# A change to a kernel

A Trainium2 kernel in raw Bass for eight cores. Each change is traced through the code before it is run; then its result is given, and at the end why.

## The inputs

From the reference program:

~~~python
D_MODEL = 2048
BATCH = 16
SEQ = 256
DEPTH = 1
DEC_BATCH = 8
DEC_SEQ = 1024
PAST_LEN = 512
GRID_W = 64
N_HEADS = 16
N_KV_HEADS = 4
HEAD_DIM = 128
ROPE_THETA = 10000.0
Q_BLOCK = 128
N_RET_HEADS = 8
RET_KEY_DIM = 128
RET_VAL_DIM = 256
RET_CHUNK = 128
D_FF = ((8 * D_MODEL // 3 + 255) // 256) * 256
EPS = 1e-6
ATTN_Q = N_HEADS * HEAD_DIM
ATTN_KV = N_KV_HEADS * HEAD_DIM
RET_QK = N_RET_HEADS * RET_KEY_DIM
RET_V = N_RET_HEADS * RET_VAL_DIM
IN_SPLITS = (ATTN_Q, ATTN_KV, ATTN_KV, RET_QK, RET_QK, RET_V, RET_V, D_MODEL, D_MODEL)
IN_OFFSETS = tuple(sum(IN_SPLITS[:i + 1]) for i in range(len(IN_SPLITS) - 1))
N_IN = sum(IN_SPLITS)
kernel_name = 'hybrid_gqa_retention_prefix_dit_step'
def setup_inputs(seed: int = 0) -> dict:
    key = jax.random.key(seed)
    ks = jax.random.split(key, 32)
    f32 = jnp.float32
    def nrm(k, shape, scale):
        return jax.random.normal(k, shape, f32) * scale
    base_decay = jnp.log(2.0 ** (5.0 + jnp.arange(N_RET_HEADS, dtype=f32)) - 1.0)
    return {
        'x_prompt': nrm(ks[0], (BATCH, SEQ, D_MODEL), 1.0),
        'x_sample': nrm(ks[1], (DEC_BATCH, DEC_SEQ, D_MODEL), 1.0),
        'cache_attn_k': nrm(ks[2], (DEC_BATCH, DEPTH, PAST_LEN, N_KV_HEADS, HEAD_DIM), 1.0),
        'cache_attn_v': nrm(ks[3], (DEC_BATCH, DEPTH, PAST_LEN, N_KV_HEADS, HEAD_DIM), 1.0),
        'state_ret_fwd': nrm(ks[4], (DEC_BATCH, DEPTH, N_RET_HEADS, RET_KEY_DIM, RET_VAL_DIM), 0.5),
        'state_ret_bwd': nrm(ks[5], (DEC_BATCH, DEPTH, N_RET_HEADS, RET_KEY_DIM, RET_VAL_DIM), 0.5),
        'c': nrm(ks[6], (DEC_BATCH, D_MODEL), 1.0),
        'c_ctx': nrm(ks[7], (D_MODEL,), 1.0),
        'norm_attn': 1.0 + nrm(ks[8], (DEPTH, D_MODEL), 0.01),
        'norm_ffn': 1.0 + nrm(ks[9], (DEPTH, D_MODEL), 0.01),
        'w_mod': nrm(ks[10], (DEPTH, D_MODEL, 6 * D_MODEL), 0.5 * D_MODEL ** -0.5),
        'b_mod': nrm(ks[11], (DEPTH, 6 * D_MODEL), 0.01),
        'w_in': nrm(ks[12], (DEPTH, D_MODEL, N_IN), D_MODEL ** -0.5),
        'q_norm': 1.0 + nrm(ks[13], (DEPTH, HEAD_DIM), 0.01),
        'k_norm': 1.0 + nrm(ks[14], (DEPTH, HEAD_DIM), 0.01),
        'ret_decay_fwd': base_decay[None, :] + nrm(ks[15], (DEPTH, N_RET_HEADS), 0.01),
        'ret_decay_bwd': base_decay[None, :] + nrm(ks[16], (DEPTH, N_RET_HEADS), 0.01),
        'ret_norm': 1.0 + nrm(ks[17], (DEPTH, RET_V), 0.01),
        'w_branch_attn': nrm(ks[18], (DEPTH, ATTN_Q, D_MODEL), ATTN_Q ** -0.5),
        'w_branch_ret': nrm(ks[19], (DEPTH, RET_V, D_MODEL), RET_V ** -0.5),
        'w_out': nrm(ks[20], (DEPTH, D_MODEL, D_MODEL), D_MODEL ** -0.5),
        'w_ffn_gate': nrm(ks[21], (DEPTH, D_MODEL, D_FF), D_MODEL ** -0.5),
        'w_ffn_up': nrm(ks[22], (DEPTH, D_MODEL, D_FF), D_MODEL ** -0.5),
        'w_ffn_down': nrm(ks[23], (DEPTH, D_FF, D_MODEL), D_FF ** -0.5),
        'final_norm': 1.0 + nrm(ks[24], (D_MODEL,), 0.01),
    }
~~~

## The kernel

This version passes the check below. Parts that the changes do not touch are left out, as marked.

~~~python
import math
import bisect
from contextlib import ExitStack
import numpy as np
import concourse.bass as bass
import concourse.mybir as mybir
# ... lines 7 to 12 stand in the diff
DFF = 5632
NIN = 13312
EPS = 1e-6
NTOK = 1536
NSLOT = 4
STOP = 99
SLOTE = 4096
# ... lines 20 to 26 stand in the diff
    t += [(0, 16, 5120 + 256 * i, 256) for i in range(32)]
    return t
def w_in_index(c0):
# ... lines 30 to 33 left out
    return 28 + (c0 - 5120) // 256
TILES = {
    "w_mod": [(0, 16, 256 * i, 256) for i in range(48)],
# ... lines 37 to 46 stand in the diff
    for (_, nk, _, nc_) in TILES[name]:
        offs.append(o)
        o += 128 * nk * nc_
    return offs, o
def pack_weight(name, W):
    W = np.asarray(W, dtype=np.float32)
    offs, total = tile_offsets(name)
    out = np.empty((total,), np.float32)
    for (r0, nk, c0, nc_), o in zip(TILES[name], offs):
        blk = W[r0:r0 + nk * 128, c0:c0 + nc_].reshape(nk, 128, nc_).transpose(1, 0, 2)
        out[o:o + 128 * nk * nc_] = blk.reshape(-1)
    return out
class Buf:
    __slots__ = ("name", "last_w", "readers", "excl", "by_eng")
    def __init__(self, name="", excl=False):
        self.name = name
        self.last_w = None
        self.readers = []
        self.excl = excl
        self.by_eng = {}
# ... lines 67 to 74 left out
        self.last = None
class Op:
    __slots__ = ("eng", "fn", "deps", "signal", "cnt", "dsem", "dval", "is_dma", "epoch", "idx", "cdep")
    def __init__(self, eng, fn, epoch, idx):
# ... lines 79 to 84 left out
        self.dsem = None
# ... lines 86 to 98 left out
class Kern:
    ENGS = ("pe", "act", "dve", "pool", "sp")
    def __init__(self, nc, stack):
# ... lines 102 to 104 left out
        self.sem = {e: stack.enter_context(nc.semaphore("s_" + e)) for e in self.ENGS}
# ... lines 106 to 118 left out
    def dsem(self, name, group=False, exempt=False):
        d = DSem(self.stack.enter_context(self.nc.semaphore("d_" + name)), name, group, exempt)
        self.dsems.append(d)
        return d
    def _adddep(self, op, d):
# ... lines 124 to 131 left out
        if d.is_dma:
            if op.is_dma and d.dsem is op.dsem and d.dsem.group:
# ... lines 134 to 177 left out
    def dma(self, queue, fn, dsem, reads=(), writes=(), is_out=False, bar=False):
# ... lines 179 to 181 left out
        o.dsem = dsem
        dsem.n += 1
        o.dval = 16 * dsem.n
        dsem.last = o
# ... lines 186 to 190 left out
    def flush(self):
# ... lines 192 to 198 left out
        for e in self.ENGS:
            h = self.h[e]
            known = self.known[e]
            for o in self.pending[e]:
                need = {}
                for d in o.deps:
                    if d.is_dma:
                        key, val = d.dsem.h, (16 * d.dsem.n if d.dsem.group else d.dval)
# ... lines 207 to 216 left out
                if o.is_dma:
                    ins.then_inc(o.dsem.h, 16)
# ... lines 219 to 221 left out
    def barrier(self):
        fin = {}
        for e in ("pe", "act", "dve", "pool"):
            o = self.lastop[e]
            if o is not None and not o.is_dma and o.epoch == self.epoch:
                o.signal = True
                fin[e] = o
        self.finals[self.epoch] = fin
        deps = list(fin.values())
        for d in self.dsems:
            if not d.exempt and d.last is not None:
                deps.append(d.last)
        self.flush()
        self.epoch += 1
        self.bar_deps = deps
        self.bar_pending = {"pe", "act", "dve", "sp"}
    def finish(self):
# ... lines 239 to 241 left out
        for o in self.out_dmas:
            if fin.get(o.dsem.h, 0) < o.dval:
                fin[o.dsem.h] = o.dval
        for key, val in fin.items():
            h.wait_ge(key, val)
def build():
    nc = bass.Bass("TRN2", target_bir_lowering=False)
    def din(name, shape):
        return nc.dram_tensor(name, list(shape), F32, kind="ExternalInput").ap()
    def dout(name, shape):
        return nc.dram_tensor(name, list(shape), F32, kind="ExternalOutput").ap()
    x_d = din("x", [NTOK, D])
# ... lines 254 to 258 left out
    ctab_d = din("ctab", [128, NCT])
# ... lines 260 to 264 left out
    def wt(nm, idx):
        (_, nk, _, nc_) = TILES[nm][idx]
        o = woffs[nm][idx]
# ... lines 268 to 273 stand in the diff
    nsf_d = dout("nsf", [2, 8, 128, 256])
    nsb_d = dout("nsb", [2, 8, 128, 256])
    with ExitStack() as st0:
        K = Kern(nc, st0)
        uniq = [0]
        def sbt(st, name, shape, dt):
            uniq[0] += 1
            return st.enter_context(nc.sbuf_tensor(f"sb_{name}_{uniq[0]}", list(shape), dt))
        def MM(out, lhsT, rhs, start, stop, reads, writes):
            K.op("pe", lambda: nc.tensor.matmul(out, lhsT=lhsT, rhs=rhs, start=start, stop=stop), reads, writes)
        def TRP(out, in_, ident, reads, writes):
            K.op("pe", lambda: nc.tensor.transpose(out, in_, ident), reads, writes)
        def ACT(out, in_, func, reads, writes, scale=1.0, bias=0.0, accum_out=None):
            if accum_out is None:
                K.op("act", lambda: nc.scalar.activation(out=out, in_=in_, func=func, bias=bias, scale=scale), reads, writes)
            else:
                K.op("act", lambda: nc.scalar.activation(out=out, in_=in_, func=func, bias=bias, scale=scale, accum_out=accum_out), reads, writes)
        def TS(out, in0, s1, s2, op0, op1, reads, writes):
            if s2 is None:
                K.op("dve", lambda: nc.vector.tensor_scalar(out=out, in0=in0, scalar1=s1, scalar2=None, op0=op0), reads, writes)
            else:
                K.op("dve", lambda: nc.vector.tensor_scalar(out=out, in0=in0, scalar1=s1, scalar2=s2, op0=op0, op1=op1), reads, writes)
        def TT(out, in0, in1, op, reads, writes):
            K.op("dve", lambda: nc.vector.tensor_tensor(out=out, in0=in0, in1=in1, op=op), reads, writes)
        def STT(out, in0, scalar, in1, op0, op1, reads, writes):
            K.op("dve", lambda: nc.vector.scalar_tensor_tensor(out=out, in0=in0, scalar=scalar, in1=in1, op0=op0, op1=op1), reads, writes)
        def CPV(out, in_, reads, writes):
            K.op("dve", lambda: nc.vector.tensor_copy(out=out, in_=in_), reads, writes)
        def CPA(out, in_, reads, writes):
            K.op("act", lambda: nc.scalar.copy(out=out, in_=in_), reads, writes)
# ... lines 304 to 310 stand in the diff
        sct = sbt(st0, "sct", [128, 16, 2], BF16)
# ... lines 312 to 324 stand in the diff
        cb = Buf("const")
        csem = K.dsem("const", group=True)
# ... lines 327 to 338 stand in the diff
                i = rot["mm"] % 4
            elif group == "mm2":
                i = (0, 1, 5)[rot["mm2"] % 3]
            elif group == "bo":
                i = 2 + rot["bo"] % 2
            elif group == "aux":
                i = 4 + rot["aux"] % 2
            else:
                i = 6 + rot["tr"] % 2
            rot[group] += 1
            return pbk[i], pbb[i]
        def wload(parts):
            s = rot["w"] % NSLOT
            rot["w"] += 1
            for src, off in parts:
                ne = src.shape[1]
                DMA("pool", wsl[s][:, off:off + ne], src, wsem[s], [], [wbuf[s]])
            return wsl[s], wbuf[s]
        def wview(slot, off, nk, ncol):
            return slot[:, off:off + nk * ncol].rearrange("p (k n) -> p k n", k=nk)
# ... lines 359 to 365 stand in the diff
        if STOP <= -5:
            K.finish()
# ... lines 368 to 383 left out
        mb2 = Buf("mod2")
        modq = list(range(48 if STOP >= 0 else 0))
        def mod_step(n=1, bk_=None):
            for _ in range(n):
# ... lines 388 to 390 left out
                slot, wb = wload([(wt("w_mod", cblk), 0)])
                wv = wview(slot, 0, 16, 256)
# ... lines 393 to 402 left out
        def mod_flush():
            mod_step(len(modq))
            if not gsf_done[0]:
# ... lines 406 to 411 stand in the diff
                return
            k_ = min(n, 16 - (48 - len(modq)))
# ... lines 414 to 419 left out
        def col(t3, j, w):
            return t3[:, j, w:w + 1]
# ... lines 422 to 430 left out
        for seg in SEGS:
            if STOP < 1 or (STOP < 5 and seg["name"] == "P"):
                continue
            tok0, ntok, w, latent = seg["tok0"], seg["ntok"], seg["w"], seg["latent"]
# ... lines 435 to 441 stand in the diff
                with ExitStack() as st1:
                    xsl = [sbt(st1, f"xsl{i}", [128, D], F32) for i in range(2)]
                    xn = [sbt(st1, f"xn{i}", [128, D], BF16) for i in range(2)]
# ... lines 445 to 450 left out
                    def p1_A(t):
                        s = t % 2
                        DMA("sp", xsl[s][:], x_d[tok0 + t * 128: tok0 + (t + 1) * 128, :], xsem[s], [], [xb[s]])
# ... lines 454 to 485 left out
                K.barrier()
# ... lines 487 to 494 left out
                def acc_fm(bk, bkb, ncols, lhs_fn, rhs_fn, nk, reads_fn):
                    for k in range(nk):
                        MM(bk[:, 0:ncols], lhs_fn(k), rhs_fn(k), k == 0, k == nk - 1, reads_fn(k), [bkb])
                with ExitStack() as st2:
                  if STOP >= 2:
# ... lines 500 to 506 left out
                      t1_ = [sbt(st2, f"t1{i}", [128, 512], F32) for i in range(2)]
                      t2_ = [sbt(st2, f"t2{i}", [128, 512], F32) for i in range(2)]
                      nrm_i = [0]
# ... lines 510 to 515 stand in the diff
                          vout = sbt(st2, "vout", [128, 4, 512], F32)
                      kTb = [[Buf() for _ in range(12)] for _ in range(4)]
                      vb = [[Buf() for _ in range(2)] for _ in range(12)]
# ... lines 519 to 521 left out
                      rdb = [Buf(), Buf()]
                      pTb = [Buf() for _ in range(3)]
                      cksem = cvsem
                      def qk_norm_A(bk, bkb, normcol):
# ... lines 526 to 528 left out
                          sqt, rst, knt = sqt_[pi], rst_[pi], knt_[pi]
                          sqb, rsb, knb = sqb_[pi], rsb_[pi], knb_[pi]
# ... lines 531 to 536 left out
                      def qk_norm_B(pi, dst, dstbufs, tokc0, is_k_out=None):
                          n = 512
                          knt, t1, t2 = knt_[pi], t1_[pi], t2_[pi]
                          knb, t1b, t2b = knb_[pi], t1b_[pi], t2b_[pi]
# ... lines 541 to 548 stand in the diff
                              if is_k_out is not None:
                                  g = is_k_out
                                  tb_, tbb = bank("tr")
# ... lines 552 to 597 left out
                      if not latent:
                          DMA("sp", nk_d.rearrange("(t p) c -> p t c", p=128), kout[:], osem, [koutb], [], is_out=True)
# ... lines 600 to 611 left out
                      if not latent:
                          DMA("sp", nv_d.rearrange("(t p) c -> p t c", p=128), vout[:], osem, [voutb], [], is_out=True)
                      if latent:
                          DMA("pool", vall[:, 8:12, :], cv_d.rearrange("(c p) n -> p c n", p=128), cksem, [],
                              [vb[8 + c][jj] for c in range(4) for jj in range(2)], bar=True)
                          for c in range(4):
                              DMA("sp", cks[:], ck_d[c * 128:(c + 1) * 128, :], xsem[0], [], [ckb])
# ... lines 619 to 645 left out
                      def q_attn(g, j):
                          if True:
# ... lines 648 to 661 left out
                              for idx in range(len(steps)):
                                  hl, q0, qn, i, kc, nkc, un = steps[idx]
                                  if idx + 2 < len(steps):
                                      emit_st(idx + 2)
                                  ob, obb = obanks[un % 2]
# ... lines 667 to 671 left out
                                  MM(db[:, 0:qn], onesb[:], p_[:, 0:qn], i == 0, i == nkc - 1, [cb, pTb[idx % 3]], [dbb])
                                  if i == nkc - 1:
                                      head = 4 * g + hl
# ... lines 675 to 682 stand in the diff
                      q_proj_chain(*qtiles[0])
                      for qi_, (g, j) in enumerate(qtiles):
# ... lines 685 to 687 left out
                K.barrier()
                with ExitStack() as st3:
                  if STOP >= 3:
                      def two(name, shape, dt):
                          return [sbt(st3, f"{name}{i}", shape, dt) for i in range(2)]
# ... lines 693 to 705 left out
                      Sfb = sbt(st3, "Sfb", [128, 8, 256], BF16)
                      Sbb = sbt(st3, "Sbb", [128, 8, 256], BF16)
# ... lines 708 to 713 stand in the diff
                          if n is None:
                              return [Buf(), Buf()]
                          return [[Buf() for _ in range(n)] for _ in range(2)]
# ... lines 717 to 719 left out
                      sgb = [[[Buf() for _ in range(2)] for _ in range(2)] for _ in range(2)]
# ... lines 721 to 793 left out
                      def chain_gen(h):
                          pp = h % 2
                          for si, (c0, ncs) in enumerate(seg["seqs"]):
                              Sf, Sfx = S32[2 * si], S32b[2 * si]
                              Sb_, Sbx = S32[2 * si + 1], S32b[2 * si + 1]
                              if latent:
                                  DMA("sp", Sf[:], sf_d[h, :, :], ssem[2 * si], [], [Sfx])
                                  DMA("sp", Sb_[:], sb_d[h, :, :], ssem[2 * si + 1], [], [Sbx])
# ... lines 802 to 819 left out
                              if not latent:
                                  DMA("sp", nsf_d[si, h, :, :], Sf[:], ssem[2 * si], [Sfx], [], is_out=True)
                                  DMA("sp", nsb_d[si, h, :, :], Sb_[:], ssem[2 * si + 1], [Sbx], [], is_out=True)
# ... lines 823 to 851 left out
                          def tailB_fn(cp):
                              tb_, tbb = bank("tr")
                              tpv = tb_[:].bitcast(BF16)
                              for e2 in range(2):
                                  for e in range(2):
                                      TRP(tpv[:, (2 * e2 + e) * 128:(2 * e2 + e + 1) * 128], ont[e2][:, e * 128:(e + 1) * 128], identb[:],
                                          [onb[e2], cb], [tbb])
# ... lines 859 to 867 stand in the diff
                              nxt_ = head_fn(cp + 1) if cp + 1 < ncp else None
                              tailA_fn(cur, cp)
                              yield
# ... lines 871 to 876 stand in the diff
                      for h in range(8):
                          nxt = proj_gen(h + 1) if h + 1 < 8 else None
                          for _ in chain_gen(h):
# ... lines 880 to 882 left out
                          if nxt is not None:
# ... lines 884 to 1047 stand in the diff
def _const_table():
    ct = np.zeros((128, NCT), np.float32)
# ... lines 1050 to 1081 left out
def kernel(x_prompt, x_sample, cache_attn_k, cache_attn_v, state_ret_fwd, state_ret_bwd, c, c_ctx,
# ... lines 1083 to 1085 left out
    x_prompt, x_sample = f(x_prompt), f(x_sample)
    ctab = _const_table()
# ... lines 1088 to 1094 stand in the diff
        "w_u": pack_weight("w_u", w_ffn_up[0]), "w_d": pack_weight("w_d", w_ffn_down[0]),
    }
# ... lines 1097 to 1139 left out
~~~

## The check

Each version is built for the chip and then run in the instruction-level simulator with its race detector on. The run must end, and the outputs must be finite and agree with the reference within bounds. A version can fail by a data race, a semaphore race, a deadlock, NaN or inf, wrong values, a read of memory that it has not written, or a refusal by the build. The simulator fills memory that was never written with NaN and refuses most reads of bytes that still belong to an earlier tile.

## Change 1, to the kernel above

~~~diff
--- before.py
+++ after.py
@@ -7,6 +7,7 @@
 from concourse.bass_utils import run_bass_kernel_spmd
 F32 = mybir.dt.float32
 BF16 = mybir.dt.bfloat16
+I32 = mybir.dt.int32
 AF = mybir.ActivationFunctionType
 ALU = mybir.AluOpType
 D = 2048
@@ -20,7 +21,6 @@
 PC_BMOD, PC_NA, PC_NF, PC_FN, PC_RN, PC_C, PC_CC, PC_QN, PC_KN, PC_DF, PC_DB, NPC = 0, 96, 112, 128, 144, 160, 176, 192, 193, 194, 202, 210
 CT_ID, CT_RM, CT_DF, CT_MF, CT_DB, CT_MB, CT_I2, CT_XF, CT_XB, CT_ZF, CT_ZB, CT_COS, CT_SIN, NCT = (
     0, 128, 256, 384, 512, 640, 768, 896, 1024, 1152, 1153, 1154, 2178, 3202)
-FFN_GROUPS = [(0, 5), (5, 5), (10, 4), (14, 4), (18, 4)]
 def _w_in_tiles():
     t = [(0, 16, 256 * i, 256) for i in range(12)]
     t += [(0, 16, 3072 + 128 * i, 128) for i in range(16)]
@@ -37,10 +37,10 @@
     "w_in": _w_in_tiles(),
     "w_ba": [(0, 16, 256 * i, 256) for i in range(8)],
     "w_br": [(0, 16, 256 * i, 256) for i in range(8)],
-    "w_out": [(0, 16, 256 * i, 256) for i in range(8)],
+    "w_out": [(1024 * kc, 8, 512 * n, 512) for n in range(4) for kc in range(2)],
     "w_g": [(0, 16, 256 * i, 256) for i in range(22)],
     "w_u": [(0, 16, 256 * i, 256) for i in range(22)],
-    "w_d": [(256 * tl0, 2 * ntl, 256 * cgo, 256) for (tl0, ntl) in FFN_GROUPS for cgo in range(8)],
+    "w_d": [(1024 * kc, 8 if kc < 5 else 4, 512 * n, 512) for n in range(4) for kc in range(6)],
 }
 def tile_offsets(name):
     offs, o = [], 0
@@ -268,6 +268,10 @@
         return wflat[nm][o:o + 128 * nk * nc_].rearrange("(p e) -> p e", p=128)
     def win_t(c0):
         return wt("w_in", w_in_index(c0))
+    fnr_d = din("fnr", [D])
+    oas_d = nc.dram_tensor("oas", [16, 128, NTOK], BF16, kind="Internal").ap()
+    ors_d = nc.dram_tensor("ors", [16, 128, NTOK], BF16, kind="Internal").ap()
+    grow_d = nc.dram_tensor("grow", [4, D], F32, kind="Internal").ap()
     y_d = dout("y", [NTOK, D])
     nk_d = dout("nk", [512, 512])
     nv_d = dout("nv", [512, 512])
@@ -304,7 +308,7 @@
         def DMA(queue, out, in_, dsem, reads, writes, is_out=False, bar=False):
             eng = nc.sync if queue == "sp" else nc.gpsimd
             K.dma(queue, lambda: eng.dma_start(out=out, in_=in_), dsem, reads, writes, is_out=is_out, bar=bar)
-        ctab = sbt(st0, "ctab", [128, NCT], F32)
+        ctab = sbt(st0, "ctab", [128, CT_COS], F32)
         pcol = sbt(st0, "pcol", [128, NPC], F32)
         identb = sbt(st0, "identb", [128, 128], BF16)
         onesb = sbt(st0, "onesb", [128, 128], BF16)
@@ -312,13 +316,13 @@
         modt = sbt(st0, "modt", [128, 96, 2], F32)
         gsa = sbt(st0, "gsa", [128, 16, 2], F32)
         gsf = sbt(st0, "gsf", [128, 16, 2], F32)
+        gT = sbt(st0, "gT", [64, 128], F32)
+        gstage = sbt(st0, "gstage", [128, 4, 16], F32)
         lg = sbt(st0, "lg", [128, 16], F32)
         gch = sbt(st0, "gch", [128, 16], F32)
         zt = sbt(st0, "zt", [128, 16], F32)
         tmp16 = sbt(st0, "tmp16", [128, 16], F32)
         wsl = [sbt(st0, f"wsl{i}", [128, SLOTE], BF16) for i in range(NSLOT)]
-        oaT = sbt(st0, "oaT", [128, 16, 1024], BF16)
-        orT = sbt(st0, "orT", [128, 16, 1024], BF16)
         pbk = [st0.enter_context(nc.psum_tensor(f"pbk{i}", [128, 512], F32)) for i in range(8)]
         pbb = [Buf(f"pbk{i}", excl=True) for i in range(8)]
         ident = ctab[:, CT_ID:CT_ID + 128]
@@ -327,12 +331,20 @@
         mb = Buf("mod")
         wbuf = [Buf(f"w{i}") for i in range(NSLOT)]
         wsem = [K.dsem(f"w{i}", exempt=True) for i in range(NSLOT)]
-        oab = [[Buf() for _ in range(2)] for _ in range(16)]
-        orb = [[Buf() for _ in range(8)] for _ in range(16)]
+        oasb = [[Buf() for _ in range(3)] for _ in range(16)]
+        orsb = [[Buf() for _ in range(3)] for _ in range(16)]
+        growb = Buf()
+        oaS = [sbt(st0, f"oaS{i}", [128, 512], BF16) for i in range(2)]
+        oaSb = [Buf(), Buf()]
+        spsem = [K.dsem(f"sp{i}") for i in range(4)]
+        ldsem = [K.dsem("ldo"), K.dsem("ldr")]
+        grsem = K.dsem("grow")
+        bcsem = [K.dsem("bc0"), K.dsem("bc1")]
         osem = K.dsem("out")
         xsem = [K.dsem("x0"), K.dsem("x1")]
         ssem = [K.dsem(f"st{i}") for i in range(4)]
         cvsem = K.dsem("cv")
+        csnsem = K.dsem("csn")
         rot = {"mm": 0, "aux": 0, "tr": 0, "w": 0, "mm2": 0, "bo": 0}
         def bank(group):
             if group == "mm":
@@ -359,7 +371,7 @@
         def rstd_from(dst, src, n, reads, writes):
             ACT(dst, src, AF.Ln, reads, writes, scale=1.0 / n, bias=EPS)
             ACT(dst, dst, AF.Exp, writes, writes, scale=-0.5)
-        DMA("sp", ctab[:], ctab_d[:, :], csem, [], [cb])
+        DMA("sp", ctab[:], ctab_d[:, 0:CT_COS], csem, [], [cb])
         DMA("sp", pcol[:], pcols_d[:, :], csem, [], [cb])
         K.op("dve", lambda: nc.vector.memset(onesb[:], 1.0), [], [cb])
         CPA(identb[:], ident, [cb], [cb])
@@ -406,6 +418,14 @@
                 gsf_done[0] = True
                 for w in range(2):
                     STT(gsf[:, :, w], modt[:, 64:80, w], 1.0, pcol[:, PC_NF:PC_NF + 16], ALU.add, ALU.mult, [mb2, cb], [mb2])
+                for w in range(2):
+                    for gi, c0 in ((0, 32), (1, 80)):
+                        gsrc = gstage[:, 2 * w + gi, :]
+                        TS(gsrc, modt[:, c0:c0 + 16, w], 0.5 if gi == 0 else 1.0, None, ALU.mult, None, [mb2], [mb2])
+                tb_, tbb = bank("tr")
+                TRP(tb_[0:64, 0:128], gstage[:].rearrange("p g k -> p (g k)"), ident, [mb2, cb], [tbb])
+                CPV(gT[:], tb_[0:64, 0:128], [tbb], [mb2])
+                DMA("sp", grow_d.rearrange("g (k p) -> (g k) p", p=128), gT[:], grsem, [mb2], [growb])
         gsa_done = [False]
         def mod_first(n):
             if gsa_done[0]:
@@ -435,7 +455,7 @@
             ntile = ntok // 128
             nblk = ntok // 512
             with ExitStack() as stS:
-                hT = sbt(stS, "hT", [128, 16, 1024], BF16)
+                hT = sbt(stS, "hT", [128, 16, ntok], BF16)
                 hTb = [[Buf() for _ in range(16)] for _ in range(8)]
                 def hreads(k, nb):
                     return [hTb[4 * nb + i][k] for i in range(4)]
@@ -510,6 +530,9 @@
                       pT = [sbt(st2, f"pT{i}", [128, 512], BF16) for i in range(3)]
                       rdt = [sbt(st2, f"rdt{i}", [128, 512], F32) for i in range(2)]
                       if latent:
+                          csn = sbt(st2, "csn", [128, 2, 1024], F32)
+                          csb = Buf()
+                          DMA("sp", csn[:], ctab_d[:, CT_COS:CT_COS + 2048].rearrange("p (a t) -> p a t", a=2), csnsem, [], [csb], bar=True)
                           cks = sbt(st2, "cks", [128, 512], F32)
                       else:
                           kout = sbt(st2, "kout", [128, 4, 512], F32)
@@ -541,8 +564,8 @@
                           if latent:
                               ab2, abb2 = bank("aux")
                               MM(ab2[:, 0:n], ctab[:, CT_RM:CT_RM + 128], knt[:], True, True, [knb, cb], [abb2])
-                              TT(t1[:], knt[:], ctab[:, CT_COS + tokc0:CT_COS + tokc0 + n], ALU.mult, [knb, cb], [t1b])
-                              TT(t2[:], ab2[:, 0:n], ctab[:, CT_SIN + tokc0:CT_SIN + tokc0 + n], ALU.mult, [abb2, cb], [t2b])
+                              TT(t1[:], knt[:], csn[:, 0, tokc0:tokc0 + n], ALU.mult, [knb, csb], [t1b])
+                              TT(t2[:], ab2[:, 0:n], csn[:, 1, tokc0:tokc0 + n], ALU.mult, [abb2, csb], [t2b])
                               TT(dst, t1[:], t2[:], ALU.add, [t1b, t2b], dstbufs)
                           else:
                               CPA(dst, knt[:], [knb], dstbufs)
@@ -675,8 +698,10 @@
                                       rd_ = rdt[un % 2]
                                       K.op("dve", lambda db=db, qn=qn, rd_=rd_: nc.vector.reciprocal(out=rd_[:, 0:qn], in_=db[:, 0:qn]),
                                            [dbb], [rdb[un % 2]])
-                                      TT(oaT[:, head, q0:q0 + qn], ob[:, 0:qn], rd_[:, 0:qn], ALU.mult, [obb, rdb[un % 2]],
-                                         [oab[head][q0 // 512]])
+                                      os_, osb = oaS[un % 2], oaSb[un % 2]
+                                      TT(os_[:, 0:qn], ob[:, 0:qn], rd_[:, 0:qn], ALU.mult, [obb, rdb[un % 2]], [osb])
+                                      DMA("sp", oas_d[head, :, tok0 + q0:tok0 + q0 + qn], os_[:, 0:qn], spsem[un % 2], [osb],
+                                          [oasb[head][(tok0 + q0) // 512]])
                               if latent:
                                   mod_step(1)
                       qtiles = [(g, j) for g in range(4) for j in range(2)]
@@ -708,6 +733,8 @@
                       S32 = [sbt(st3, f"S32_{i}", [128, 256], F32) for i in range(4)]
                       sc = [sbt(st3, f"sc{i}", [128, 512], BF16) for i in range(2)]
                       ont = [sbt(st3, f"ont{i}", [128, 256], BF16) for i in range(2)]
+                      orS = two("orS", [128, 2, 1024], BF16)
+                      orSb = [Buf(), Buf()]
                       st6 = sbt(st3, "st6", [128, 2, 6], F32)
                       mv = sbt(st3, "mv", [128, 2, 4], F32)
                       def twob(n=None):
@@ -859,9 +886,9 @@
                               for e2 in range(2):
                                   c = cp * 2 + e2
                                   for e in range(2):
-                                      STT(orT[:, 2 * h + e, c * 128:(c + 1) * 128], tpv[:, (2 * e2 + e) * 128:(2 * e2 + e + 1) * 128],
+                                      STT(orS[pp][:, e, c * 128:(c + 1) * 128], tpv[:, (2 * e2 + e) * 128:(2 * e2 + e + 1) * 128],
                                           pcol[:, PC_RN + 2 * h + e:PC_RN + 2 * h + e + 1], sgT[pp][:, e, c * 128:(c + 1) * 128],
-                                          ALU.mult, ALU.mult, [tbb, cb, sgb[pp][e][c // 4]], [orb[2 * h + e][c]])
+                                          ALU.mult, ALU.mult, [tbb, cb, sgb[pp][e][c // 4]], [orSb[pp]])
                           ncp = nchunk // 2
                           cur = head_fn(0)
                           for cp in range(ncp):
@@ -871,6 +898,9 @@
                               tailB_fn(cp)
                               yield
                               cur = nxt_
+                          for e in range(2):
+                              DMA("sp", ors_d[2 * h + e, :, tok0:tok0 + ntok], orS[pp][:, e, 0:ntok], spsem[2 + pp], [orSb[pp]],
+                                  [orsb[2 * h + e][(tok0 + i * 512) // 512] for i in range(nblk)])
                       g0 = proj_gen(0)
                       for _ in g0:
                           pass
@@ -884,164 +914,153 @@
                               for _ in nxt:
                                   pass
                 K.barrier()
-            with ExitStack() as st4:
-              if STOP >= 4:
-                  xT = sbt(st4, "xT", [128, 16, 512], F32)
-                  hB = sbt(st4, "hB", [128, 16, 512], BF16)
-                  mT = sbt(st4, "mT", [128, 16, 512], BF16)
-                  iot = [sbt(st4, f"iot{i}", [128, D], F32) for i in range(2)]
-                  tA = sbt(st4, "tA", [128, 2, 512], F32)
-                  sgu = [sbt(st4, f"sgu{i}", [128, 2, 512], BF16) for i in range(2)]
-                  sga, sgr = sgu[0], sgu[1]
-                  rs4 = sbt(st4, "rs4", [128, 512], F32)
-                  tmpf2 = [sbt(st4, f"tmpf{i}", [128, 512], F32) for i in range(2)]
-                  tB = tmpf2[0]
-                  sq4 = [sbt(st4, f"sq4_{i}", [128, 512], BF16) for i in range(2)]
-                  xTb = [Buf() for _ in range(16)]
-                  hBb = [Buf() for _ in range(16)]
-                  mTb = [Buf() for _ in range(16)]
-                  iob = [Buf(), Buf()]
-                  rsb4 = Buf()
-                  tmpb2 = [Buf(), Buf()]
-                  tBb = tmpb2[0]
-                  tAb = [Buf(), Buf()]
-                  sgub = [Buf(), Buf()]
-                  sgab, sgrb = sgub[0], sgub[1]
-                  sq4b = [Buf(), Buf()]
-                  sqi = [0]
-                  ioi = [0]
-                  def sumsq_sq(j):
-                      s = sqi[0] % 2
-                      sqi[0] += 1
-                      ACT(sq4[s][:], xT[:, j, :], AF.Square, [xTb[j]], [sq4b[s]])
-                      return s
-                  def sumsq_mm(s, first, last, ssbk, ssbb):
-                      MM(ssbk[:], onesb[:], sq4[s][:], first, last, [sq4b[s], cb], [ssbb])
-                  def sumsq_chunk(j, first, last, ssbk, ssbb):
-                      sumsq_mm(sumsq_sq(j), first, last, ssbk, ssbb)
-                  mod_flush()
-                  for tb in range(nblk):
-                      t0 = tok0 + tb * 512
-                      l0 = tb * 512
-                      for t in range(4):
-                          s = ioi[0] % 2
-                          ioi[0] += 1
-                          DMA("sp", iot[s][:], x_d[t0 + t * 128: t0 + (t + 1) * 128, :], xsem[s], [], [iob[s]])
-                          for k4 in range(4):
-                              tb_, tbb = bank("tr")
-                              for kk in range(4):
-                                  k = k4 * 4 + kk
-                                  TRP(tb_[:, kk * 128:(kk + 1) * 128], iot[s][:, k * 128:(k + 1) * 128], ident, [iob[s], cb], [tbb])
-                              dst = xT[:, k4 * 4:(k4 + 1) * 4, t * 128:(t + 1) * 128]
-                              src = tb_[:].rearrange("p (k t) -> p k t", k=4)
-                              if k4 % 2 == 0:
-                                  CPA(dst, src, [tbb], [xTb[k4 * 4 + i] for i in range(4)])
-                              else:
-                                  CPV(dst, src, [tbb], [xTb[k4 * 4 + i] for i in range(4)])
-                      ssbk, ssbb = pbk[5], pbb[5]
-                      for j in range(16):
-                          sumsq_chunk(j, j == 0, j == 15, ssbk, ssbb)
-                      rstd_from(rs4[:], ssbk[:], D, [ssbb], [rsb4])
-                      for j in range(16):
-                          STT(tmpf2[j % 2][:], xT[:, j, :], col(gsa, j, w), rs4[:], ALU.mult, ALU.mult, [xTb[j], mb, rsb4], [tmpb2[j % 2]])
-                          ACT(hB[:, j, :], tmpf2[j % 2][:], AF.Identity, [tmpb2[j % 2], mb], [hBb[j]], bias=col(modt, j, w))
-                      for cg in range(8):
-                          slot, wb = wload([(win_t(9216 + 256 * cg), 0)])
+                with ExitStack() as st4:
+                      reg = sbt(st4, "reg", [128, 44, 512], BF16)
+                      mT = sbt(st4, "mT", [128, 16, 512], BF16)
+                      x1 = sbt(st4, "x1", [128, 4, D], F32)
+                      bc = [sbt(st4, f"bc{i}", [128, D], F32) for i in range(2)]
+                      xnn = [sbt(st4, f"xnn{i}", [128, D], BF16) for i in range(2)]
+                      sga = sbt(st4, "sga", [128, 2, 512], F32)
+                      sgr = sbt(st4, "sgr", [128, 2, 512], F32)
+                      sgu = sga[:].rearrange("p a b -> p (a b)").bitcast(BF16).rearrange("p (a b c) -> p a b c", a=2, b=2)
+                      tA = sbt(st4, "tA", [128, 2, 512], F32)
+                      tB = [sbt(st4, f"tB{i}", [128, 512], F32) for i in range(2)]
+                      st = sbt(st4, "st", [128, 4, 8], F32)
+                      sti = sbt(st4, "sti", [128, 4, 2], I32)
+                      regb = [Buf() for _ in range(44)]
+                      mTb = [Buf() for _ in range(16)]
+                      x1b = [[Buf() for _ in range(4)] for _ in range(4)]
+                      bcb = [Buf(), Buf()]
+                      xnb4 = [Buf(), Buf()]
+                      sgab, sgrb, tAb, tBb = ([Buf(), Buf()] for _ in range(4))
+                      stb4 = [Buf() for _ in range(4)]
+                      rotB = [0]
+                      def tmpf():
+                          i = rotB[0] % 2
+                          rotB[0] += 1
+                          return tB[i], tBb[i]
+                      def rsqrt(t):
+                          b = [stb4[t]]
+                          x_, h_, y_, u_ = (st[:, t, i:i + 1] for i in (4, 5, 6, 7))
+                          TT(st[:, t, 4:6], st[:, t, 0:2], st[:, t, 2:4], ALU.add, b, b)
+                          TT(x_, st[:, t, 4:5], st[:, t, 5:6], ALU.add, b, b)
+                          TS(x_, x_, 1.0 / D, EPS, ALU.mult, ALU.add, b, b)
+                          TS(h_, x_, -0.5, None, ALU.mult, None, b, b)
+                          TS(sti[:, t, 0:1], x_.bitcast(I32), 1, None, ALU.arith_shift_right, None, b, b)
+                          TS(y_.bitcast(I32), sti[:, t, 0:1], -1.0, 1597463007.0, ALU.mult, ALU.add, b, b)
+                          for _ in range(3):
+                              TT(u_, y_, y_, ALU.mult, b, b)
+                              TS(u_, u_, h_, 1.5, ALU.mult, ALU.add, b, b)
+                              TT(y_, y_, u_, ALU.mult, b, b)
+                          return y_
+                      def sumsq(t, n):
+                          ACT(xnn[t % 2][:, n * 512:(n + 1) * 512], x1[:, t, n * 512:(n + 1) * 512], AF.Square, [x1b[t][n]],
+                              [stb4[t], xnb4[t % 2]], accum_out=st[:, t, n:n + 1])
+                      def gate(cg, e, ho, dst, dstb, slot, wb, tb):
                           wv = wview(slot, 0, 16, 256)
-                          for e in range(2):
-                              bk, bkb = bank("mm")
-                              acc_fm(bk, bkb, 512, lambda k: wv[:, k, e * 128:(e + 1) * 128], lambda k: hB[:, k, :], 16, lambda k: [wb, hBb[k]])
-                              ACT(sga[:, e, :], bk[:], AF.Sigmoid, [bkb], [sgab])
-                          slot, wb = wload([(win_t(11264 + 256 * cg), 0)])
-                          wv = wview(slot, 0, 16, 256)
-                          for e in range(2):
-                              bk, bkb = bank("mm")
-                              acc_fm(bk, bkb, 512, lambda k: wv[:, k, e * 128:(e + 1) * 128], lambda k: hB[:, k, :], 16, lambda k: [wb, hBb[k]])
-                              ACT(sgr[:, e, :], bk[:], AF.Sigmoid, [bkb], [sgrb])
-                          slot, wb = wload([(wt("w_ba", cg), 0)])
-                          wv = wview(slot, 0, 16, 256)
-                          for e in range(2):
-                              bk, bkb = bank("mm")
-                              acc_fm(bk, bkb, 512, lambda k: wv[:, k, e * 128:(e + 1) * 128], lambda k: oaT[:, k, l0:l0 + 512], 16,
-                                     lambda k: [wb, oab[k][tb]])
-                              TT(tA[:, e, :], bk[:], sga[:, e, :], ALU.mult, [bkb, sgab], [tAb[e]])
-                          slot, wb = wload([(wt("w_br", cg), 0)])
-                          wv = wview(slot, 0, 16, 256)
-                          for e in range(2):
-                              bk, bkb = bank("mm")
-                              acc_fm(bk, bkb, 512, lambda k: wv[:, k, e * 128:(e + 1) * 128], lambda k: orT[:, k, l0:l0 + 512], 16,
-                                     lambda k: [wb] + [orb[k][4 * tb + i] for i in range(4)])
-                              TT(tB[:], bk[:], sgr[:, e, :], ALU.mult, [bkb, sgrb], [tBb])
-                              TT(mT[:, 2 * cg + e, :], tA[:, e, :], tB[:], ALU.add, [tAb[e], tBb], [mTb[2 * cg + e]])
-                      pend = None
-                      for cg in range(8):
-                          slot, wb = wload([(wt("w_out", cg), 0)])
-                          wv = wview(slot, 0, 16, 256)
-                          for e in range(2):
-                              j = 2 * cg + e
-                              bk, bkb = bank("mm")
-                              acc_fm(bk, bkb, 512, lambda k: wv[:, k, e * 128:(e + 1) * 128], lambda k: mT[:, k, :], 16, lambda k: [wb, mTb[k]])
-                              if pend is not None:
-                                  sumsq_mm(pend[0], pend[1] == 0, False, ssbk, ssbb)
-                              STT(xT[:, j, :], bk[:], col(modt, 32 + j, w), xT[:, j, :], ALU.mult, ALU.add, [bkb, mb2, xTb[j]], [xTb[j]])
-                              pend = (sumsq_sq(j), j)
-                      sumsq_mm(pend[0], False, True, ssbk, ssbb)
-                      rstd_from(rs4[:], ssbk[:], D, [ssbb], [rsb4])
-                      for j in range(16):
-                          STT(tmpf2[j % 2][:], xT[:, j, :], col(gsf, j, w), rs4[:], ALU.mult, ALU.mult, [xTb[j], mb2, rsb4], [tmpb2[j % 2]])
-                          ACT(hB[:, j, :], tmpf2[j % 2][:], AF.Identity, [tmpb2[j % 2], mb2], [hBb[j]], bias=col(modt, 48 + j, w))
-                      for gi, (tl0, ntl) in enumerate(FFN_GROUPS):
-                          nch = 2 * ntl
-                          for ti in range(ntl):
-                              c0 = 256 * (tl0 + ti)
-                              slot, wb = wload([(wt("w_g", tl0 + ti), 0)])
+                          bk, bkb = bank("mm")
+                          acc_fm(bk, bkb, 512, lambda k: wv[:, k, e * 128:(e + 1) * 128], lambda k: hT[:, k, tb * 512:(tb + 1) * 512], 16,
+                                 lambda k: [wb] + hreads(k, tb))
+                          ACT(dst[:, e, :], bk[:], AF.Tanh, [bkb], [dstb[e]], scale=0.5)
+                      mod_flush()
+                      fnb_src = fnr_d.partition_broadcast(128)
+                      for tb in range(nblk):
+                          t0 = tok0 + tb * 512
+                          blk = t0 // 512
+                          for t in range(4):
+                              DMA("sp", x1[:, t, :], x_d[t0 + t * 128: t0 + (t + 1) * 128, :], xsem[t % 2], [], x1b[t])
+                          DMA("sp", reg[:, 0:16, :], oas_d[:, :, t0:t0 + 512].rearrange("k p t -> p k t"), ldsem[0],
+                              [oasb[k][blk] for k in range(16)], regb[0:16])
+                          DMA("sp", reg[:, 16:32, :], ors_d[:, :, t0:t0 + 512].rearrange("k p t -> p k t"), ldsem[1],
+                              [orsb[k][blk] for k in range(16)], regb[16:32])
+                          DMA("sp", bc[0][:], grow_d[2 * w, :].partition_broadcast(128), bcsem[0], [growb], [bcb[0]])
+                          DMA("sp", bc[1][:], grow_d[2 * w + 1, :].partition_broadcast(128), bcsem[1], [growb], [bcb[1]])
+                          for cg in range(8):
+                              slot, wb = wload([(win_t(9216 + 256 * cg), 0)])
+                              for e in range(2):
+                                  gate(cg, e, 0, sga, sgab, slot, wb, tb)
+                              slot, wb = wload([(win_t(11264 + 256 * cg), 0)])
+                              for e in range(2):
+                                  gate(cg, e, 1, sgr, sgrb, slot, wb, tb)
+                              for src, r0 in (("w_ba", 0), ("w_br", 16)):
+                                  slot, wb = wload([(wt(src, cg), 0)])
+                                  wv = wview(slot, 0, 16, 256)
+                                  for e in range(2):
+                                      bk, bkb = bank("mm")
+                                      acc_fm(bk, bkb, 512, lambda k: wv[:, k, e * 128:(e + 1) * 128], lambda k: reg[:, r0 + k, :], 16,
+                                             lambda k: [wb, regb[r0 + k]])
+                                      if r0 == 0:
+                                          STT(tA[:, e, :], sga[:, e, :], 1.0, bk[:], ALU.add, ALU.mult, [bkb, sgab[e]], [tAb[e]])
+                                      else:
+                                          tb2, tb2b = tmpf()
+                                          STT(tb2[:], sgr[:, e, :], 1.0, bk[:], ALU.add, ALU.mult, [bkb, sgrb[e]], [tb2b])
+                                          TT(mT[:, 2 * cg + e, :], tA[:, e, :], tb2[:], ALU.add, [tAb[e], tb2b], [mTb[2 * cg + e]])
+                          for n in range(4):
+                              ns = slice(n * 512, (n + 1) * 512)
+                              ws = [wload([(wt("w_out", 2 * n + kc), 0)]) for kc in range(2)]
+                              wvs = [wview(s_, 0, 8, 512) for s_, _ in ws]
+                              for t in range(4):
+                                  bk, bkb = bank("mm")
+                                  acc_fm(bk, bkb, 512, lambda k: mT[:, k, t * 128:(t + 1) * 128], lambda k: wvs[k // 8][:, k % 8, :], 16,
+                                         lambda k: [ws[k // 8][1], mTb[k]])
+                                  tb2, tb2b = tmpf()
+                                  TT(tb2[:], bk[:], bc[0][:, ns], ALU.mult, [bkb, bcb[0]], [tb2b])
+                                  TT(x1[:, t, ns], x1[:, t, ns], tb2[:], ALU.add, [x1b[t][n], tb2b], [x1b[t][n]])
+                                  sumsq(t, n)
+                          DMA("sp", bc[0][:], fnb_src, bcsem[0], [], [bcb[0]])
+                          for t in range(4):
+                              y_ = rsqrt(t)
+                              TS(xnn[t % 2][:], x1[:, t, :], y_, None, ALU.mult, None, x1b[t] + [stb4[t]], [xnb4[t % 2]])
+                              for k8 in range(2):
+                                  tb_, tbb = bank("tr")
+                                  tpv = tb_[:].bitcast(BF16)
+                                  for kk in range(8):
+                                      k = k8 * 8 + kk
+                                      TRP(tpv[:, kk * 128:(kk + 1) * 128], xnn[t % 2][:, k * 128:(k + 1) * 128], identb[:], [xnb4[t % 2], cb], [tbb])
+                                  for kk in range(8):
+                                      k = k8 * 8 + kk
+                                      dst = mT[:, k, t * 128:(t + 1) * 128]
+                                      src = tpv[:, kk * 128:(kk + 1) * 128]
+                                      if k8 == 0:
+                                          ACT(dst, src, AF.Identity, [tbb, mb2], [mTb[k]], scale=col(gsf, k, w), bias=col(modt, 48 + k, w))
+                                      else:
+                                          TS(dst, src, col(gsf, k, w), col(modt, 48 + k, w), ALU.mult, ALU.add, [tbb, mb2], [mTb[k]])
+                          for ti in range(22):
+                              slot, wb = wload([(wt("w_g", ti), 0)])
                               wv = wview(slot, 0, 16, 256)
-                              su = sgu[ti % 2]
+                              su = sgu[:, ti % 2]
                               for e in range(2):
                                   bk, bkb = bank("mm")
-                                  acc_fm(bk, bkb, 512, lambda k: wv[:, k, e * 128:(e + 1) * 128], lambda k: hB[:, k, :], 16, lambda k: [wb, hBb[k]])
-                                  ACT(su[:, e, :], bk[:], AF.Silu, [bkb], [sgub[ti % 2]])
-                              slot, wb = wload([(wt("w_u", tl0 + ti), 0)])
+                                  acc_fm(bk, bkb, 512, lambda k: wv[:, k, e * 128:(e + 1) * 128], lambda k: mT[:, k, :], 16, lambda k: [wb, mTb[k]])
+                                  ACT(su[:, e, :], bk[:], AF.Silu, [bkb], [sgab[ti % 2]])
+                              slot, wb = wload([(wt("w_u", ti), 0)])
                               wv = wview(slot, 0, 16, 256)
                               for e in range(2):
                                   ci = 2 * ti + e
                                   bk, bkb = bank("mm")
-                                  acc_fm(bk, bkb, 512, lambda k: wv[:, k, e * 128:(e + 1) * 128], lambda k: hB[:, k, :], 16, lambda k: [wb, hBb[k]])
-                                  TT(mT[:, ci, :], bk[:], su[:, e, :], ALU.mult, [bkb, sgub[ti % 2]], [mTb[ci]])
-                          r0 = 256 * tl0
-                          lastg = gi == len(FFN_GROUPS) - 1
-                          pend = None
-                          for cgo in range(8):
-                              slot, wb = wload([(wt("w_d", 8 * gi + cgo), 0)])
-                              wv = wview(slot, 0, nch, 256)
-                              for e in range(2):
-                                  j = 2 * cgo + e
-                                  bk, bkb = bank("mm")
-                                  acc_fm(bk, bkb, 512, lambda k: wv[:, k, e * 128:(e + 1) * 128], lambda k: mT[:, k, :], nch, lambda k: [wb, mTb[k]])
-                                  if pend is not None:
-                                      sumsq_mm(pend[0], pend[1] == 0, False, ssbk, ssbb)
-                                  STT(xT[:, j, :], bk[:], col(modt, 80 + j, w), xT[:, j, :], ALU.mult, ALU.add, [bkb, mb2, xTb[j]], [xTb[j]])
-                                  if lastg:
-                                      pend = (sumsq_sq(j), j)
-                          if lastg:
-                              sumsq_mm(pend[0], False, True, ssbk, ssbb)
-                      rstd_from(rs4[:], ssbk[:], D, [ssbb], [rsb4])
-                      for j in range(16):
-                          STT(xT[:, j, :], xT[:, j, :], pcol[:, PC_FN + j:PC_FN + j + 1], rs4[:], ALU.mult, ALU.mult, [xTb[j], cb, rsb4], [xTb[j]])
-                      for t in range(4):
-                          s = ioi[0] % 2
-                          ioi[0] += 1
-                          for j4 in range(4):
-                              tb_, tbb = bank("tr")
-                              for jj in range(4):
-                                  j = j4 * 4 + jj
-                                  TRP(tb_[:, jj * 128:(jj + 1) * 128], xT[:, j, t * 128:(t + 1) * 128], ident, [xTb[j], cb], [tbb])
-                              if j4 % 2 == 0:
-                                  CPA(iot[s][:, j4 * 512:(j4 + 1) * 512], tb_[:], [tbb], [iob[s]])
-                              else:
-                                  CPV(iot[s][:, j4 * 512:(j4 + 1) * 512], tb_[:], [tbb], [iob[s]])
-                          DMA("sp", y_d[t0 + t * 128: t0 + (t + 1) * 128, :], iot[s][:], xsem[s], [iob[s]], [], is_out=True)
-            K.barrier()
+                                  acc_fm(bk, bkb, 512, lambda k: wv[:, k, e * 128:(e + 1) * 128], lambda k: mT[:, k, :], 16, lambda k: [wb, mTb[k]])
+                                  TT(reg[:, ci, :], bk[:], su[:, e, :], ALU.mult, [bkb, sgab[ti % 2]], [regb[ci]])
+                          for n in range(4):
+                              ns = slice(n * 512, (n + 1) * 512)
+                              bks = [(pbk[4 * (n % 2) + t], pbb[4 * (n % 2) + t]) for t in range(4)]
+                              for kc in range(6):
+                                  nk = 8 if kc < 5 else 4
+                                  slot, wb = wload([(wt("w_d", 6 * n + kc), 0)])
+                                  wv = wview(slot, 0, nk, 512)
+                                  for t in range(4):
+                                      for kk in range(nk):
+                                          k = 8 * kc + kk
+                                          MM(bks[t][0][:], reg[:, k, t * 128:(t + 1) * 128], wv[:, kk, :], k == 0, k == 43, [wb, regb[k]], [bks[t][1]])
+                              for t in range(4):
+                                  tb2, tb2b = tmpf()
+                                  TT(tb2[:], bks[t][0][:], bc[1][:, ns], ALU.mult, [bks[t][1], bcb[1]], [tb2b])
+                                  TT(x1[:, t, ns], x1[:, t, ns], tb2[:], ALU.add, [x1b[t][n], tb2b], [x1b[t][n]])
+                                  sumsq(t, n)
+                          for t in range(4):
+                              y_ = rsqrt(t)
+                              STT(x1[:, t, :], x1[:, t, :], y_, bc[0][:], ALU.mult, ALU.mult, x1b[t] + [stb4[t], bcb[0]], x1b[t])
+                              DMA("sp", y_d[t0 + t * 128: t0 + (t + 1) * 128, :], x1[:, t, :], xsem[t % 2], x1b[t], [], is_out=True)
+                      K.barrier()
         K.finish()
         print(f"[kernel] ops={K.nops} waits={K.nwait}", flush=True)
     return nc
@@ -1088,7 +1107,7 @@
     def cols(v):
         return np.asarray(v, np.float32).reshape(-1, 128).T
     shared = {
-        "ctab": ctab,
+        "ctab": ctab, "fnr": f(final_norm),
         "w_mod": pack_weight("w_mod", w_mod[0]), "w_in": pack_weight("w_in", w_in[0]),
         "w_ba": pack_weight("w_ba", w_branch_attn[0]), "w_br": pack_weight("w_br", w_branch_ret[0]),
         "w_out": pack_weight("w_out", w_out[0]), "w_g": pack_weight("w_g", w_ffn_gate[0]),
~~~

### Trace

1. Hunks in order.
   - `I32` is added and `FFN_GROUPS` removed. `w_out` and `w_d` are repacked in 512-column tiles.
   - New DRAM: `fnr`, `oas`, `ors`, `grow`. `ctab` is cut to `CT_COS` columns.
   - `gT` and `gstage` are added; `oaT` and `orT` go. New: `oaS`, `spsem`, `ldsem`, `grsem`, `bcsem`, `csnsem`.
   - `mod_flush` now writes the gate rows. `hT` is sized by `ntok`. `csn` holds cos and sin.
   - Attention output spills to `oas` and retention output to `ors`.
   - Phase 4 is rewritten token-major inside `stS`, with `reg`, `x1`, `bc`, an integer-seeded rsqrt and `xsem[t % 2]`.

2. Weight tiles. `w_out` has n outside and kc inside, so `2 * n + kc` is right. `w_d` index `6 * n + kc` has 5*8+4 = 44 row chunks, matching `k == 43`. The largest tile is 8*512 = 4096 elements, exactly `SLOTE`. Two `w_out` slots are live at once, out of four.

3. Space in phase 4, bytes per partition.
   - st0: ctab 4616, pcol 840, identb and onesb 512, sct 64, modt 768, gsa and gsf 256, gT 512, gstage 256, four small tiles 256, wsl 32768, oaS 2048. Sum 42896.
   - hT at 1024 tokens: 32768.
   - st4: reg 45056, mT 16384, x1 32768, bc 16384, xnn 8192, sga, sgr, tA and tB 16384, st and sti 160. Sum 135328.
   - Total 210992, against about 212,800 usable (the Trainium skill gives about 208 KiB).
   - The passing version printed 48272 + 65536 + 98304 = 212112, so unseen st0 tiles are at most about 700 bytes and still fit. Unseen `stS` tiles cannot be counted. Phases 2 and 3 lose 65536 and gain 8192 each.

4. Gate rows. Does `grow_d[2 * w]` hold the right vector? `gstage[:, 2 * w + gi, :]` takes modt 32:48 times 0.5, or 80:96. The transpose puts (g k) on 64 partitions, and the store follows through `mb2`. The 0.5 pays for `Tanh(scale=0.5)` plus 1.0, which is twice the sigmoid. Loads of `bc` read `growb`, so they follow the store.

5. cos/sin. `csn` reads 2048 columns from 1154, and sin begins at 2178 = 1154+1024. Its readers list `csb`. The load is on sp with `bar=True`, and sp is in `bar_pending`, so reuse of phase 1 bytes is covered.

6. `oas` spill. For un = 0 and un = 2 both use `oaS[0]` and `spsem[0]`. The TT of un 2 writes `oaSb[0]`, whose reader is the DMA of un 0, so the second DMA cannot be in flight beside the first. Distinct waits on `spsem[0]` therefore stay ordered.

7. `ors` spill. Per head two DMAs (e = 0, 1) go out on `spsem[2 + pp]` together. Is a partial count ever waited for? The next writer of `orS[pp]` depends on both readers, hence the pair's full count. The reload depends on all 16 `orsb[k][blk]`, hence the last count. No printed consumer takes only e = 0, so this sharing does not hurt.

8. rsqrt. Input is the sum of four partials: st[4:6] = [0:2]+[2:4], then their sum. The shift runs on an int32 view. The seed `-1.0 * i + 1597463007.0` passes through fp32 and loses about 64 units near 1.07e9, which three Newton steps absorb. `h_` is fp32 [P,1], legal with an immediate 1.5. `stb4[t]` chains all of it.

9. PSUM and aliases. `sgu` views 1024 fp32 as 2x2x512 bf16; half `ti % 2` occupies exactly `sga[:, ti % 2, :]`, guarded by `sgab[ti % 2]`. The bf16 transposes fill 8*128 = 1024 columns of one bank. The down projection uses banks 0-3 then 4-7, through `pbb`, which also covers the tr banks 6 and 7. `hT` replaces the recomputed `hB`, read through `hreads(k, tb)`.

10. `x1` loads: `DMA("sp", x1[:, t, :], ..., xsem[t % 2], [], x1b[t])` for t = 0..3. Take base V on `xsem[0]`. t = 0 gets `dval` V+16 and t = 2 gets V+32; t = 1 and 3 do the same on `xsem[1]`. What orders t = 2 behind t = 0? They write different Bufs (`x1b[0]`, `x1b[2]`), read none, and the destinations differ. In the old phase 4 `iot[s]` had two buffers for two semaphores, so a write-after-read dependency separated the uses; that is gone.

11. Who waits on the lower value? In the w_out loop at n = 0, t = 0, `TT(x1[:, t, ns], x1[:, t, ns], tb2[:], ...)` reads `x1b[0][0]`, whose writer is the t = 0 load. `flush` uses `16 * d.dsem.n if d.dsem.group else d.dval`; `xsem` is not a group, so the wait is V+16. If both loads are still in flight at this wait, increments of t = 2 can help meet V+16. The Trainium skill's DMA page describes just this: two DMAs sharing a semaphore let the lower wait pass before the first has landed, and one queue does not order completion.

12. The same shape at the end of a block: y stores for t = 0 and t = 2 share `xsem[0]`, and the next tb's load of `x1[:, 0, :]` waits on the t = 0 store only.

13. Could the wrapper chain DMAs on one semaphore? Inside `dma`, lines 179-181 and 186-190 are left out. The printed part only counts `dsem.n`, sets `dval` and stores `dsem.last`, whose one printed use is `barrier`. The printed group exception in `_adddep` skips deps rather than adding any. On printed lines no chain exists.

14. Queue cycles. SP reloads `bc[0]` after its w_out readers, and those need only earlier SP work. Reg reloads wait on earlier down matmuls. No cycle is found.

15. Ranking. Space, tile indices, gate algebra and spills close. The x1 loads in step 10 leave a non-final wait on a semaphore that two DMAs raise, present in every block and first met in w_out at t = 0. The forecast is a semaphore race; the remaining doubt is an unseen chaining line in `dma`.

Verdict before the run: it fails with a semaphore race (chance of passing: 30 in 100).

### Result

The version failed with a semaphore race.

~~~text
SemaphoreRace: SP (I-22297) waits for semaphore $120 d_x0 >= 176, which can be met by SP (I-22290) (incremented it to 176) and also by SP (I-22294) (incremented it to 192): on hardware the wait may pass after either.
~~~

## Trying a fix

Step 12 found it: with the latent segment first, `d_x0` >= 176 is block 0's t = 0 `y_d` store, 192 its t = 2 store, and SP waits for the next x1 load. Step 10's loads share a semaphore the same way. One semaphore per t separates both.

~~~diff
--- before.py
+++ after.py
@@ -342,5 +342,5 @@
         bcsem = [K.dsem("bc0"), K.dsem("bc1")]
         osem = K.dsem("out")
-        xsem = [K.dsem("x0"), K.dsem("x1")]
+        xsem = [K.dsem(f"x{i}") for i in range(4)]
         ssem = [K.dsem(f"st{i}") for i in range(4)]
         cvsem = K.dsem("cv")
@@ -969,5 +969,5 @@
                           blk = t0 // 512
                           for t in range(4):
-                              DMA("sp", x1[:, t, :], x_d[t0 + t * 128: t0 + (t + 1) * 128, :], xsem[t % 2], [], x1b[t])
+                              DMA("sp", x1[:, t, :], x_d[t0 + t * 128: t0 + (t + 1) * 128, :], xsem[t], [], x1b[t])
                           DMA("sp", reg[:, 0:16, :], oas_d[:, :, t0:t0 + 512].rearrange("k p t -> p k t"), ldsem[0],
                               [oasb[k][blk] for k in range(16)], regb[0:16])
@@ -1060,5 +1060,5 @@
                               y_ = rsqrt(t)
                               STT(x1[:, t, :], x1[:, t, :], y_, bc[0][:], ALU.mult, ALU.mult, x1b[t] + [stb4[t], bcb[0]], x1b[t])
-                              DMA("sp", y_d[t0 + t * 128: t0 + (t + 1) * 128, :], x1[:, t, :], xsem[t % 2], x1b[t], [], is_out=True)
+                              DMA("sp", y_d[t0 + t * 128: t0 + (t + 1) * 128, :], x1[:, t, :], xsem[t], x1b[t], [], is_out=True)
                       K.barrier()
         K.finish()
~~~

Each semaphore then carries load t, store t, load t in turn. The store follows DVE work that waited for the load, and the next load waits for the store, so no two increments are open together. Barriers separate the earlier `xsem[0]` and `xsem[1]` uses. Two semaphores are added and no SBUF bytes. The remaining risk is a different fault, in values or in a left-out line, that this race hid. Chance of passing: 80 in 100.

The patched version passed the check.

The run confirms that one semaphore per t removes the reported race and that the values agree; it was not run on a chip. The patch cures the fault: it adds no wait between loads or stores of different t, keeps their overlap and the whole change, and costs two semaphores. The try states "with the latent segment first" as fact, but the order of `SEGS` is left out, so it is only likely. The load line was not tested alone.

## Why change 1 failed

Old phase 4 alternated two `iot` buffers with two semaphores, so each reuse waited for the previous DMA. On a chip, the Trainium skill's DMA page says such a wait can pass early (not run).

The trace in hindsight. Step 12 named the pair that the message likely reports; steps 10 and 11 gave the same rule for the loads.

Step 15 ranked a pair that the message does not name: "first met in w_out at t = 0". If the latent segment runs first, that `TT` makes the vector engine wait for 144, after 8 earlier increments, while the message names a wait on SP for a higher count. Why the detector did not name the load pair is not shown; the patched version separates it too.

Recounted, the 210992 and 212112 byte totals hold. The result settles step 13 for the stores: no hidden line in `dma` orders them one behind the other. The build also completed, so the space doubt in step 3 closes. Step 5 rested on the left-out meaning of `bar=True`.

To carry over. When a change raises the number of buffers rotating through a set of DMA semaphores, check that no semaphore has two DMAs in flight while something waits for the earlier count, for stores followed by reloads as well as for loads.
